# A change to a kernel

A Trainium2 kernel in raw Bass. Each change is traced through the code before it is run; then its result is given, and at the end why.

## The inputs

From the reference program:

~~~python
D_MODEL = 1024
BATCH = 1
SEQ = 512
DEPTH = 1
MEM_LEN = 256
RMS_EPS = 1e-6
RW_HEADS = 8
RW_HEAD_DIM = 64
RW_WIDTH = RW_HEADS * RW_HEAD_DIM
DECAY_LORA = 64
AAA_LORA = 64
LNX_EPS = 64e-5
L2_EPS = 1e-12
SW_HEADS = 8
SW_KV_HEADS = 2
SW_GROUP = SW_HEADS // SW_KV_HEADS
SW_HEAD_DIM = 64
SW_WIDTH = SW_HEADS * SW_HEAD_DIM
SW_KV_WIDTH = SW_KV_HEADS * SW_HEAD_DIM
WINDOW = 128
BLOCK = 128
ROPE_THETA = 10000.0
NEG_INF = -1e30
X_HEADS = 4
X_HEAD_DIM = 128
X_WIDTH = X_HEADS * X_HEAD_DIM
N_BRANCHES = 3
IN_SPLITS = (RW_WIDTH, RW_WIDTH, RW_WIDTH, DECAY_LORA, AAA_LORA, RW_WIDTH,
             SW_WIDTH, SW_KV_WIDTH, SW_KV_WIDTH, SW_WIDTH,
             X_WIDTH, X_WIDTH,
             N_BRANCHES * D_MODEL)
IN_WIDTH = sum(IN_SPLITS)
N_MEM = 256
A_HEADS = 8
HEAD_DIM = 64
A_WIDTH = A_HEADS * HEAD_DIM
IDX_HEADS = 4
IDX_DIM = 64
TOPK_MAX = 256
Q_BLOCK = 128
B_GROUPS = 8
B_WIDTH = D_MODEL - A_WIDTH
CONV_B_WIDTH = 31
MIX_WIDTH = A_WIDTH + B_WIDTH
D_FF = 2816
def setup_inputs(seed=0):
    out = dict(first_inputs(seed))
    for name, value in second_inputs(seed + 1).items():
        if name != "x":
            out[name + "_2"] = value
    return out
def setup_inputs(seed=0):
    import zlib
    import numpy as np
    out = dict(_drawn_inputs(seed))
    spreads = {}
    factors = {'mem_norm_g': 8.0,
     'w2': 3.443,
     'a0': 2.819,
     'k_k': 3.345,
     'lnx_g': 2.698,
     'lnx_b': 8.0,
     'q_norm_g': 8.0,
     'k_norm_g': 8.0,
     'sinks': 8.0,
     'xq_norm_g': 8.0,
     'xk_norm_g': 8.0,
     'norm_mix_g_2': 3.431,
     'conv_b_b_2': 3.574,
     'ln_b_g_2': 5.698,
     'ln_b_b_2': 7.142,
     'norm_cross_g_2': 8.0,
     'norm_mem_g_2': 8.0,
     'norm_ffn_g_2': 3.988,
     'ffn_conv_b_2': 6.032,
     'norm_final_g_2': 2.952}
    for name, (base, spread) in spreads.items():
        noise = np.random.default_rng([zlib.crc32(name.encode()), seed]).standard_normal(out[name].shape)
        drawn = base * np.exp(spread * noise) if base else spread * noise
        out[name] = __import__('jax').numpy.asarray(drawn.astype(out[name].dtype))
    for name, factor in factors.items():
        out[name] = (out[name] * factor).astype(out[name].dtype)
    return out
~~~

## The kernel

This version passes the check below. Parts that the changes do not touch are left out, as marked.

~~~python
import math
from contextlib import ExitStack
import numpy as np
import concourse.bass as bass
from concourse import mybir
P = 128
T = 512
NT = T // P
D = 1024
KD = D // P
M = 256
HD = 64
C = 64
# ... lines 14 to 17 left out
SEL = NT - 1
# ... lines 19 to 26 left out
COLS = {}
# ... lines 28 to 37 left out
for _name, _n in (("ones", P), ("head_ones", P), ("ident", P), ("ident64", HD), ("rot2", P),
# ... lines 39 to 42 left out
def constants():
# ... lines 44 to 52 left out
    put("ident64", np.concatenate([np.eye(HD)] * 2))
# ... lines 54 to 67 left out
    def chunks(m):
        return np.concatenate([m[s * C:(s + 1) * C, s * C:(s + 1) * C] for s in range(2)]) * 1.0
# ... lines 70 to 72 left out
    put("inclT", ((row <= col) & (row // C == col // C)) * 1.0)
    after = np.where(col > row, MASKED, 0.0)
    put("causal", np.concatenate([np.zeros((P, P)), after], 1))
    put("band", np.concatenate([np.where(col > row, 0.0, MASKED), after], 1))
    put("restart", np.broadcast_to((np.arange(T) % C != 0) * 1.0, (P, T)))
    return c
class Signal:
    def __init__(self, sem):
        self.sem, self.n = sem, 0
    def inc(self, ins):
        ins.then_inc(self.sem, 1)
        self.n += 1
def build(nc, xt, memt, mem2t, weights, cols_d, cst_d, wa2_d, pos_d, pos2_d, out_d):
# ... lines 86 to 90 left out
    ADD, SUB, MUL, MAX, MIN = ALU.add, ALU.subtract, ALU.mult, ALU.max, ALU.min
    with ExitStack() as ctx:
# ... lines 93 to 107 left out
        arena = sb("arena", [P, ARENA])
# ... lines 109 to 130 left out
        skd, sv = take(2, T), take(NT, P)
# ... lines 132 to 145 left out
        AK = take(8, C)
        WU = take(8, P)
        pair_of_chunks = WU.rearrange("p a b -> p (a b)")
        AB, XX = (pair_of_chunks[:, i * 8 * C:(i + 1) * 8 * C].rearrange("p (a b) -> p a b", a=8) for i in range(2))
        XT, YT = take(8, C), take(8, C)
        ML = take(2, 8, C)
# ... lines 152 to 156 left out
        def heads_of(a):
            return a.rearrange("p b (i t) -> p b i t", i=4)
        first_tile = [b_.rearrange("p (b i) t -> p b i t", b=2) for b_ in (AB, XX, XT, YT)]
        second_tile = [[four(a) for a in (sq[:, 2], sq[:, 3], late[:, 0], late[:, 1])],
                       [heads_of(a[:, i:i + 2, 0:2 * P]) for a in (kk, bb) for i in (0, 2)]]
        AB_, XX_, XT_, YT_ = ([[first_tile[n], second_tile[p_][n]] for p_ in range(2)] for n in range(4))
        ML_ = [ML[:, i].rearrange("p (b i) t -> p b i t", b=2) for i in range(2)]
# ... lines 164 to 175 left out
        vwi = take(NT, 68)
# ... lines 177 to 238 left out
        v_done, v_read = signal("vbank_done"), signal("vbank_read")
        a_done, a_read = signal("abank_done"), signal("abank_read")
        o_done, o_read = signal("obank_done"), signal("obank_read")
# ... lines 242 to 250 left out
        bias_ready, exp_done, p_ready, pt_ready = (signal(n) for n in ("bias_ready", "exp_done", "p_ready", "pt_ready"))
        tm_ready, ml_ready, wu_ready, state_ready, y_ready = (signal(n) for n in (
            "tm_ready", "ml_ready", "wu_ready", "state_ready", "y_ready"))
        xx_ready, xt_ready = signal("first_xx_ready"), signal("xt_ready")
        xx_next = signal("xx_of_next_level_ready")
# ... lines 256 to 291 left out
        stage("attention fill", *[A8] * (4 + 4 + 8 + 4))
        QUARTERS = (("dve", 0), ("dve", KD), ("dve", 0), ("dve", KD))
        stage("gates", *[*QUARTERS, V4, V4] * len(GATES))
        GATE_SETS = len(GATES)
# ... lines 296 to 320 left out
        FILL1 = stage_groups("attention fill", "gates")
        CROSSKV = [(who, n or KD) for who, n in stage_groups("cross kv", "conv norm")]
        GATED = [("dve", 4), ("dve", 4), ("dve", 4), ("act", 2), ("dve", 4), ("dve", 4)] * GATE_SETS
# ... lines 324 to 412 left out
        def window_jobs():
            jobs = []
            for b in range(NT):
                k0 = max(b - 1, 0) * P
                nk = (b + 1) * P - k0
                for kv in range(2):
                    for u_ in range(2):
                        rows, pairs = slice(64 * u_, 64 * u_ + 64), slice(2 * kv, 2 * kv + 2)
                        score = [[(memq[rows, 2 * kv + i, tok(b)], skd[rows, kv, k0:k0 + nk])] for i in range(2)]
                        pv = [(lambda o, rows=rows: o[rows, 0:2 * P],
# ... lines 423 to 425 left out
                        head = COLS["sinks"][0] + 4 * kv + u_
                        jobs.append((nk, HD ** -0.5, score, mask, cols[:, head:head + 3:2], pv,
                                     lambda o, rows=rows: o[rows, 0:2 * P].rearrange("p (i t) -> p i t", i=2),
                                     yb[rows, pairs, tok(b)], yb[rows, pairs, tok(b)]))
# ... lines 430 to 440 left out
        def sparse_jobs():
            jobs = []
            for b in range(NT):
# ... lines 444 to 446 left out
                for p0 in range(0, 4, n):
                    for u_ in range(2):
                        rows, pairs = slice(64 * u_, 64 * u_ + 64), slice(p0, p0 + n)
                        score = [[(q2[rows, p0 + i, tok(b)], kd[rows, 0:nk])] for i in range(n)]
                        pv = [(lambda o, rows=rows, n=n: o[rows, 0:n * P],
                               [(vwi[:, s, 0:HD], lambda pt, s=s, n=n: pt[:, n * s * P:n * (s + 1) * P]) for s in range(nk // P)])]
                        jobs.append((nk, HD ** -0.5, score, mask, None, pv,
                                     lambda o, rows=rows, n=n: o[rows, 0:n * P].rearrange("p (i t) -> p i t", i=n),
                                     mix[rows, pairs, tok(b)], None))
# ... lines 456 to 468 left out
        def paired_with(j, first):
            return j >= first and (j - first) % 2 == 0
        def scored_in(i, n, first):
            return [j for j in (i,) if j < min(n, first)] + [j for j in (i, i + 1) if paired_with(i, first) and j < n]
        def weighed_in(i, n, first):
            return [j for j in (i - 3,) if 0 <= j < first and j < n] + [
                j for j in (i - 4, i - 3) if paired_with(i - 4, first) and j < n]
        def taken_in(i, n, first):
            return [j for j in (i - 4,) if 0 <= j < first and j < n] + [
                j for j in (i - 5, i - 4) if paired_with(i - 5, first) and j < n]
        LAST_HALVES = [(KD - 2, slice(0, HT)), (KD - 1, slice(HT, T)), (KD - 2, slice(HT, T)), (KD - 1, slice(0, HT))]
        SCALED_BY_POOL = (6, 7)
        MEM_ORDER = (4, 5, 6, 7, 0, 1, 2, 3)
        v_of_jobs = []
        P_BEFORE = 8 + 16
        O_BEFORE = P_BEFORE + (2 * 5 + 2 * (2 + 2 + 2) + 2) * (NT // 2)
        KK_AT = 8
        KK_TILES = {9: (0, 1, 2), 10: (3,)}
        TANH_AT = (11, 17, 20, 23)
        KEYS_AT = (13, 18, 21, 24)
        APPLY_AT = (15, 19, 22, 25)
        MIXED = [(lwa, 12)] + [(k[:, i, :], 4 + i) for i in range(4)] + [
            (dst[:, i, :], m + i) for i in range(4) for dst, m in ((r, 0), (v, 8))]
        SPLIT = 18
        POOL_TAPS = TAPS - 1 + SPLIT - 1
        def even_fills(i):
            return 1, 1, 1
        def sparse_fills(i):
            return (1, 1, 1) if i % 2 == 0 else (1, 0, 1)
        def issued(fills, i):
            return sum(sum(fills(k)) for k in range(i + 1))
        SIDE = {"b": lambda b, i: b, "i": lambda b, i: i % 2, "s": lambda b, i: b ^ (i % 2)}
        CROSSED = ("b", "i", "b", "i", "s", "b")
        TURNED = ("s", "s", "s", "b", "i")
        def place(kind, b, i):
            return {"b": 4 * b + i, "i": 4 * (i % 2) + 2 * (i // 2) + b, "s": 4 * (b ^ (i % 2)) + i}[kind]
        def head_at(kind, at):
            return [(b, i) for b in range(2) for i in range(4) if place(kind, b, i) == at][0]
        block = ctx.enter_context(nc.Block())
        @block.tensor
        def _(pe):
# ... lines 510 to 699 left out
            def fill(work, pairs=1):
                for _ in range(pairs):
                    next(work, None)
# ... lines 703 to 708 left out
            def dense_tokens_pairs(src, tiles, n=P, normed=False, order=range(KD)):
                o = dense_bank()
                w = [weight() for _ in range(KD)]
                for t in range(tiles):
                    for i, c in enumerate(order):
# ... lines 714 to 716 left out
                        if t == tiles - 1 and i == KD - 1:
# ... lines 718 to 733 left out
            def dense_tokens(src, tiles, n=P):
                for _ in dense_tokens_pairs(src, tiles, n):
                    pass
            rings = {"v": (2, v_done, v_read), "a": (4, a_done, a_read), "o": (6, o_done, o_read)}
            def take_bank(kind):
                b0, done, read = rings[kind]
                n = state[kind]
                state[kind] += 1
# ... lines 742 to 744 left out
            def take_pair(kind):
                _, _, read = rings[kind]
                n = state[kind]
                state[kind] += 2
                if n:
                    pe.wait_ge(read.sem, n)
                return {"v": vpair, "a": apair, "o": opair}[kind]
            def norm_sums(ones, norms, tiles, n=T, first=0):
                for i in range(norms):
                    o = take_bank("a")
                    for c in range(tiles):
                        state["sq"] += 1
                        pe.wait_ge(sq_ready.sem, state["sq"])
                        s = slot(first + i * tiles + c)
                        last = mm(o[:, 0:n], ones, s[:, 0:n], start=c == 0, stop=c == tiles - 1)
                    a_done.inc(last)
# ... lines 761 to 764 left out
            def single(kind, lhsT, rhs, n=T):
                o = take_bank(kind)
                rings[kind][1].inc(mm(o[:, 0:n], lhsT, rhs, start=True, stop=True))
            att = {"p": 0, "pt": 0}
            def attention(jobs, work=iter(()), fills=even_fills, inject={}, first=99):
# ... lines 770 to 784 left out
                def weighed(js):
# ... lines 786 to 795 left out
                    for last in lasts:
                        o_done.inc(last)
                for i in range(n + 3):
                    ready = weighed_in(i, n, first)
                    scores(scored_in(i, n, first))
                    fill(work, fills(i)[0])
                    if len(ready) == 2 and first:
                        weighed(ready)
                    if 2 <= i <= n + 1:
# ... lines 805 to 814 left out
                        a_done.inc(last)
                    fill(work, fills(i)[1])
                    if len(ready) == 1 or ready and not first:
                        weighed(ready)
                    fill(work, fills(i)[2])
# ... lines 820 to 848 left out
            fill(work, 7 + 2)
            norm_sums(con("ones"), 2, 1, M)
            fill(work)
            norm_sums(con("ones"), 2, 1, M, first=2)
            fill(work, 4 + 7 + 2)
            norm_sums(con("ones"), 2, 1)
            fill(work)
            norm_sums(con("ones"), 2, 1, first=2)
            fill(work, 4 + 7 + 4)
            finish(work)
            work = stream([hs])
            fill(work, 2)
# ... lines 861 to 863 left out
            work = dense_tokens_pairs(h, NT)
            fill(work, 2)
            norm_sums(con("head_ones"), 2, 1, first=2)
            fill(work, 4)
# ... lines 868 to 901 left out
            def chunk_gram(t, o, slot_, lhs, rhs):
                last = [None, None]
                for hd, i, p0, _ in heads:
                    at = (4 * slot_ + i) * C
                    for c in range(2):
                        cols_ = tok(2 * t + c, C)
                        last[hd % 2] = mm(o[64 * c:64 * c + 64, hd % 2, at:at + C], lhs[p0:p0 + 64, i, cols_],
                                          rhs[p0:p0 + 64, i, cols_], start=True, stop=True)
                return last
            def crossed_gram(t, o, lhs, rhs):
                for hd, i, p0, _ in heads:
                    if hd % 2:
                        for c in range(2):
                            cols_ = tok(2 * t + c, C)
                            last = mm(o[64 - 64 * c:128 - 64 * c, 1, (4 + i) * C:(5 + i) * C], lhs[p0:p0 + 64, i, cols_],
                                      rhs[p0:p0 + 64, i, cols_], start=True, stop=True)
                return last
            def quad_products(o, banks, lhs, rhs, rows_in, rows_out, n=C, slot_=0):
                last = [None, None]
                for q in range(4):
                    at = 4 * slot_ * C + q * n
                    for c in range(2):
                        for side in range(2):
                            b, i = head_at(banks, 4 * side + q)
                            k0, m0 = (64 * (c ^ (SIDE[rows](b, i) if rows else 0)) for rows in (rows_in, rows_out))
                            last[side] = mm(o[m0:m0 + 64, side, at:at + n], lhs(b, i)[k0:k0 + 64, :],
                                            rhs(b, i)[k0:k0 + 64, :], start=True, stop=True)
                return last
            def of(buf, kind="b"):
                return lambda b, i: buf[:, place(kind, b, i), :]
            def head(buf, kind="b"):
                return lambda b, i: buf[:, place(kind, b, i) // 4, place(kind, b, i) % 4, :]
            def transposed(t, src):
# ... lines 935 to 937 left out
                a_done.inc(last)
            def inverse_grams(t):
                o = take_pair("o")
# ... lines 941 to 943 left out
                for ins in last:
                    o_done.inc(ins)
                o = take_pair("v")
                v_done.inc(chunk_gram(t, o, 0, bb, kk)[0])
                v_done.inc(crossed_gram(t, o, bb, kk))
            def rb_gram(t):
                o = take_pair("o")
                for ins in gram(t, o, bb, r):
                    o_done.inc(ins)
            def rk_gram(t):
                o, done = (take_pair("v"), v_done) if t % 2 == 0 else (take_pair("o"), o_done)
                for ins in gram(t, o, k, r):
                    done.inc(ins)
            def keys_by_values(t):
                pe.wait_ge(ak_ready.sem, t + 1)
                pe.wait_ge(tm_ready.sem, 4 * t + 2)
                o = take_pair("a")
                for ins in quad_products(o, "b", of(AK), lambda b, i: vT[:, tok(2 * i + b, HD)], None, "b"):
                    a_done.inc(ins)
            def weighted(t):
                pe.wait_ge(xt_ready.sem, 12 * (t // 2) + 11 + t % 2)
                pe.wait_ge(av_ready.sem, t + 1)
                o = take_pair("a")
                for ins in quad_products(o, "b", head(XT_[t // 2][t % 2], TURNED[4]), of(aT), "b", None, P):
                    a_done.inc(ins)
            def outputs_and_states(t):
# ... lines 970 to 983 left out
                o = take_pair("o")
# ... lines 985 to 992 left out
                for ins in last:
                    o_done.inc(ins)
                o = take_pair("v")
# ... lines 996 to 1001 left out
                for ins in last:
                    v_done.inc(ins)
            def state_products(cc):
# ... lines 1005 to 1007 left out
                for hd in range(8):
                    i, p0 = hd // 2, 64 * (hd % 2)
                    last = mm(o[p0:p0 + 64, i * C:(i + 1) * C], s[p0:p0 + 64, i * HD:(i + 1) * HD],
                              r[p0:p0 + 64, i, tok(cc, C)], start=True, stop=True)
                v_done.inc(last)
                if cc < 7:
                    o = take_bank("v")
                    for hd in range(8):
                        i, p0 = hd // 2, 64 * (hd % 2)
                        last = mm(o[p0:p0 + 64, i * HD:(i + 1) * HD], MT[p0:p0 + 64, cc % 2, i * HD:(i + 1) * HD],
                                  s[p0:p0 + 64, i * HD:(i + 1) * HD], start=True, stop=True)
                    v_done.inc(last)
            for p in range(NT // 2):
                t0, t1 = 2 * p, 2 * p + 1
                inverse_grams(t0)
                if p == 0:
                    pe.wait_ge(o_read.sem, gates_from)
                fill(work, 8)
                inverse_grams(t1)
# ... lines 1027 to 1070 stand in the diff
                transposed(t1, kk)
                transposed(t1, v)
                fill(work, 8)
                transposed(t1, bb)
                transposed(t1, k)
                pe.wait_ge(mn_ready.sem, t0 + 1)
                if t0:
                    state_products(2 * t0)
                rb_gram(t1)
                keys_by_values(t1)
                fill(work, 4)
                state_products(2 * t0 + 1)
                rk_gram(t1)
                weighted(t1)
                fill(work, 4)
                outputs_and_states(t1)
                fill(work, 8)
                if p:
                    finish(work)
                    last_fill = plain_sets("gates a", 4)
                    pe.wait_ge(o_read.sem, state["o"])
                pe.wait_ge(mn_ready.sem, t1 + 1)
                state_products(2 * t1)
                if p:
                    fill(last_fill)
                else:
                    fill(work, 4)
                state_products(2 * t1 + 1)
            fill(last_fill)
            for i in range(4):
                pe.wait_ge(lnx_ready.sem, 1)
                single("v", con("head_ones"), rwy[:, i, :])
                fill(last_fill)
            fill(last_fill)
            pe.wait_ge(v_read.sem, state["v"])
            fill(last_fill, 2)
            bufs["lo"] = gn_sq
            norm_sums(con("head_ones"), 2, 1)
            fill(last_fill)
# ... lines 1110 to 1123 left out
            pe.wait_ge(v_read.sem, state["v"])
            pe.wait_ge(o_read.sem, state["o"])
# ... lines 1126 to 1128 left out
            dense_tokens(h, NT, 68)
# ... lines 1130 to 1133 left out
            fill(work, 2)
            pe.wait_ge(dense_act.sem, reads("act", start["index"] + 2))
            single("v", con("rot2"), kraw)
            fill(work, 2)
            pe.wait_ge(rope_done.sem, 6 + 3)
            for t in range(SEL):
                nk = (2 + t) * P
                for hd in range(4):
                    p0 = 64 * (hd % 2)
                    single("a", qi[p0:p0 + 64, hd // 2, tok(1 + t)], kid[p0:p0 + 64, 0:nk], nk)
                    fill(work, hd % 2)
            fill(work, 22)
            pe.wait_ge(dense_act.sem, reads("act", start["front"] + 7))
            for i in range(4):
                single("v", con("rot2"), q2[:, i, :])
                fill(work)
# ... lines 1150 to 1173 left out
            pe.wait_ge(o_read.sem, state["o"])
            pe.wait_ge(v_read.sem, state["v"])
# ... lines 1176 to 1210 left out
            fast_stage("cross o", oc, lambda: pe.wait_ge(o_read.sem, state["o"] - 2), lambda: pe.wait_ge(o_read.sem, state["o"]))
# ... lines 1212 to 1293 left out
            a_done.inc(last)
            assert state["group"] == len(groups) and state["block"] == nblocks
        @block.scalar
        def _(act):
# ... lines 1298 to 1305 left out
            st = {"dense": 0, "a": 0, "norm": 0, "th": 0, "p": 0, "pt": 0, "gate": 0, "tap": 0, "product": 0, "scaled": 0,
                  "o": O_BEFORE}
            mine = [g for g, (w, _) in enumerate(groups) if w == "act"]
            def do(ins, sig=act_chain):
                sig.inc(ins)
                act.wait_ge(sig.sem, sig.n)
            def do_at(ins, sig, count):
                ins.then_inc(sig.sem, 1)
# ... lines 1314 to 1319 left out
            def a_in():
                st["a"] += 1
                act.wait_ge(a_done.sem, st["a"])
# ... lines 1323 to 1343 left out
            def norms(srcs, tiles, ln_scale, eps, out_bias="zero", n=T, scales=None, refined=False, after=None, preload=False):
# ... lines 1345 to 1348 left out
                norm_rinv(len(srcs) // tiles, ln_scale, eps, out_bias, n, refined)
            def silu_in(dst):
# ... lines 1351 to 1354 left out
                do(fn(dst, o[:, :], ACT.Copy, scale=0.5))
# ... lines 1356 to 1361 left out
            def copy_dense(dst, src, **kw):
                do(fn(dst, src, ACT.Copy, **kw), dense_act)
            def raw_tile(n):
# ... lines 1365 to 1367 left out
                do(fn(raw[:, n % 2, 1:T + 1], o[:, :], ACT.Copy), raw_ready)
# ... lines 1369 to 1374 left out
            def read_through(reading, stage_, pairs):
                while reading["done"] < through(stage_, pairs):
                    if stage_[reading["done"]][0] == "act":
                        reading["todo"].pop(0)()
                    reading["done"] += 1
            def attention(jobs, stage_=(), todo=(), fills=even_fills, before={}, first=99, outputs=False):
# ... lines 1381 to 1383 left out
                reading = {"done": 0, "todo": list(todo)}
                for i in range(n + 3 if outputs else n + 2):
                    read_through(reading, stage_, issued(fills, i - 2))
                    if i in before:
                        before[i]()
                    if outputs and 1 <= i <= n:
# ... lines 1390 to 1394 left out
                        for u_ in range(U):
                            pb = bufs["att"][0][:, s, u_ * nk:(u_ + 1) * nk]
                            ins = fn(pb, pb, ACT.Copy, scale=small[:, s, 8 + u_:9 + u_])
                            if u_ < U - 1:
                                do(ins)
                            else:
                                do_at(ins, p_ready, P_BEFORE + st["scaled"])
# ... lines 1402 to 1417 left out
                    if 2 <= i <= n + 1:
# ... lines 1419 to 1421 left out
                        if outputs and i >= 4:
                            act.wait_ge(o_done.sem, o_base + i - 3 + paired_with(i - 4, first))
                        elif st["pt"] > 2:
                            act.wait_ge(o_done.sem, st["pt"] - 2 + (i >= 4 and paired_with(i - 4, first)))
                        w = len(score) * nk
                        do(fn(bufs["att"][1][:, (st["pt"] - 1) % 2, 0:w], o[:, 0:w], ACT.Copy), pt_ready)
                        a_read_inc()
                        read_through(reading, stage_, issued(fills, i - 1) + fills(i)[0])
                    for j in taken_in(i + 1, n, first) if outputs else ():
                        view, dst = jobs[j][6:8]
                        st["o"] += 1
                        act.wait_ge(o_done.sem, st["o"] + paired_with(j, first))
                        do_at(fn(dst, view(bank[6 + (st["o"] - 1) % 2]), ACT.Copy), o_read, st["o"])
                read_through(reading, stage_, 4 * len(stage_))
            def a_read_inc(n=1):
                act.sem_inc(a_read.sem, n)
                a_read.n += n
            def a_pair():
                st["a"] += 2
                act.wait_ge(a_done.sem, st["a"])
                return apair
            def token_rows(dst):
                do(fn(dst, a_in()[:, :], ACT.Copy), tm_ready)
                a_read_inc()
            def crossed(dst, src):
                do(fn(dst[:, 0:4], src[:, :, 0], ACT.Copy))
                do(fn(dst[0:64, 4:8], src[64:128, :, 1], ACT.Copy))
                do(fn(dst[64:128, 4:8], src[0:64, :, 1], ACT.Copy), tm_ready)
# ... lines 1450 to 1502 left out
            copy_dense(sv, dense_in()[:, :].rearrange("p (s d) -> p s d", s=NT))
# ... lines 1504 to 1512 left out
            def decay_tanh(i):
# ... lines 1514 to 1519 left out
                a_read_inc()
                o = a_in()
                do(fn(E[5], o[:, :], ACT.Tanh, bias=col("a0", i, of=half), scale=0.5), decay_th)
                a_read_inc()
# ... lines 1524 to 1539 left out
            reading = {"done": 0, "todo": [gate] * GATE_SETS}
            act.wait_ge(o_read.sem, 24)
            def keys_and_values(t):
                if t:
                    act.wait_ge(mn_ready.sem, t)
                crossed(aT[:, :, 0:HD], a_in()[:, :].rearrange("p (i b d) -> p i b d", i=4, b=2))
                a_read_inc()
                token_rows(vT)
            def weighted_values():
                o = a_pair()
                do(fn(aT.rearrange("p (b i) d -> p b i d", b=2)[:, :, :, HD:P],
                      o[:, :, 0:4 * HD].rearrange("p b (i d) -> p b i d", i=4), ACT.Copy), av_ready)
                a_read_inc(2)
            def weights_out():
# ... lines 1554 to 1571 stand in the diff
                weights_out()
                read_through(reading, GATED, u0 + 30)
                keys_and_values(2 * p + 1)
                token_rows(bT)
                token_rows(kT)
                read_through(reading, GATED, u0 + 34)
                weighted_values()
                read_through(reading, GATED, u0 + 36)
                weights_out()
                read_through(reading, GATED, u0 + 42)
            read_through(reading, GATED, GATE_PAIRS * GATE_SETS)
            act.wait_ge(lnx_ready.sem, 5)
            bufs["lo"] = gn_sq
# ... lines 1585 to 1608 left out
            copy_dense(vwi, dense_in()[:, 0:NT * 68].rearrange("p (t d) -> p t d", t=NT))
# ... lines 1610 to 1613 left out
            def glu_value(i):
                do(fn(ga[:, i % 2], dense_in()[:, :], ACT.Copy), glu_ready)
                dense_act_inc()
            def taps(n):
                while n and st["tap"] < TAPS + SPLIT:
# ... lines 1619 to 1623 left out
                    else:
# ... lines 1625 to 1627 left out
                        do(fn(cprod[:, k % 4], u[:, i, w:w + T], ACT.Copy, scale=weight_), tap_ready)
# ... lines 1629 to 1631 left out
            def relus(t):
                nk = (2 + t) * P
                for hd in range(4):
# ... lines 1635 to 1639 left out
                    a_read_inc()
# ... lines 1641 to 1692 left out
            do(fn(gpad[:, 1, 2:T + 2], dense_in()[:, :], ACT.Copy), ffn_g)
            dense_act_inc()
            def copy_p1(n):
# ... lines 1696 to 1698 left out
                do(fn(p1_sbuf, set_banks(n)[0][:, 0:HT], ACT.Copy), p1_copied)
# ... lines 1700 to 1732 left out
        def _(dve):
# ... lines 1734 to 1743 left out
            def do(ins, sig=dve_chain):
                sig.inc(ins)
                dve.wait_ge(sig.sem, sig.n)
            def signal_now(sig):
                dve.sem_inc(sig.sem, 1)
                sig.n += 1
            def tt(out, a, b, op, sig=dve_chain):
                do(V.tensor_tensor(out, a, b, op), sig)
# ... lines 1752 to 1757 left out
            def copy(out, a, sig=dve_chain):
                do(V.tensor_copy(out, a), sig)
# ... lines 1760 to 1768 left out
            def read_through(reading, stage_, pairs):
                while reading["done"] < through(stage_, pairs):
                    f = reading["todo"].pop(0)
                    if f is not None:
                        f()
                    reading["done"] += 1
# ... lines 1775 to 1797 left out
            def angles(src, name, sig, which, raw_=tmp[:, 0], out=trig, parts=(0, 1)):
                if 0 in parts:
                    dve.wait_ge(src.sem, 16)
                    copy(tmp[:, 1], raw_.bitcast(i32))
# ... lines 1802 to 1814 left out
            def apply_norm(g, n=T, tiles=KD, src=x, dst=h):
                ri = rinv_in(0, n)
                for i in range(tiles):
                    stt(dst[:, i, :], src[:, i, :], col(g, i), ri, MUL, MUL, h_ready if dst is h else dve_chain)
                signal_now(norm_applied)
            def scaled_start(dst0, dst1):
# ... lines 1821 to 1829 left out
                signal_now(norm_applied)
# ... lines 1831 to 1846 left out
            def rope_key_sums():
                halves_ = slice(0, HD), slice(HD, P)
                for s in (1, 0):
                    own, other = halves_[s], halves_[1 - s]
                    tt(tmp[own, 0], tmp[own, 0], tmp[own, 1], ADD)
                    copy(skd[own, s, :], tmp[own, 0])
                    copy(skd[other, s, :], tmp[own, 0], rope_done)
            def rope(dst, src):
                tt(tmp[:, 0], src, trig[:, 1], MUL)
                o = v_in()
                tt(tmp[:, 1], o[:, :], trig[:, 0], MUL, v_read)
                tt(dst, tmp[:, 0], tmp[:, 1], ADD, rope_done)
            def rope_keys():
                tt(tmp[:, 0], kraw, trig[:, 1], MUL)
                o = v_in()
                tt(tmp[:, 1], o[:, :], trig[:, 0], MUL, v_read)
                for dst, rows in ((kid, slice(64, 128)), (kd, slice(0, 64))):
                    for u_ in range(2):
                        tt(dst[64 * u_:64 * u_ + 64, :], tmp[rows, 0], tmp[rows, 1], ADD, rope_done if u_ else dve_chain)
            def attention(jobs, stage_=(), todo=(), fills=even_fills, after={}, first=99, outputs=True, later={}):
                n = len(jobs)
                reading = {"done": 0, "todo": list(todo)}
                def counted_by_act(sig):
                    sig.n += 1
                def scored(j):
# ... lines 1872 to 1881 left out
                    else:
                        for u_ in range(U):
                            part = slice(u_ * nk, (u_ + 1) * nk)
                            do(V.tensor_tensor_reduce(bufs["att"][0][:, s, part], o[:, part], mask, 1.0, TAKEN, ADD, MAX,
                                                      mx[:, u_:u_ + 1]), v_read if u_ == U - 1 else dve_chain)
# ... lines 1887 to 1891 left out
                for i in range(n + 4):
                    read_through(reading, stage_, issued(fills, i - 2))
                    if i == first and i:
                        dve.wait_ge(exp_done.sem, st["att"])
                        signal_now(v_read)
                    for j in scored_in(i, n, first):
                        scored(j)
                    if 1 <= i <= n and outputs:
# ... lines 1900 to 1904 left out
                        if mask is None and i != first:
                            signal_now(v_read)
# ... lines 1907 to 1913 left out
                    for j in taken_in(i, n, first):
                        if not outputs:
                            st["o"] += 1
                            counted_by_act(o_read)
# ... lines 1918 to 1920 left out
                        dve.wait_ge(o_done.sem, st["o"] + paired_with(j, first))
                        o = view(bank[6 + (st["o"] - 1) % 2])
                        if gate is None:
                            copy(dst, o, o_read)
                        else:
                            tt(dst, o, gate, MUL, o_read)
# ... lines 1927 to 1937 left out
                read_through(reading, stage_, 4 * len(stage_))
# ... lines 1939 to 1962 left out
            signal_now(norm_applied)
# ... lines 1964 to 1986 left out
            def plain_take(name, n, dst):
# ... lines 1988 to 1994 left out
                copy(p1_sbuf, a[:, 0:HT])
# ... lines 1996 to 2009 left out
            early, late_ = ([h[:, c0:c0 + 4, t0:t0 + HT] for c0 in (0, 4)] for t0 in (0, HT))
# ... lines 2011 to 2044 left out
            def kk_apply(tiles):
                for i in tiles:
# ... lines 2047 to 2049 left out
            def decay_sums(i):
# ... lines 2051 to 2055 left out
                sums = E[1].rearrange("p (c t) -> p c t", t=C)
                tt(gexp[:, i, 0:7], sums[:, 0:7, C - 1], sums[:, 0:7, C // 2 - 1], SUB)
                tt(gexp[:, i, 0:7], gexp[:, i, 0:7], sums[:, 1:8, C // 2 - 1], ADD)
                tt(E[2].rearrange("p (c t) -> p c t", t=C), sums, sums[:, :, C // 2 - 1:C // 2].broadcast_to([P, T // C, C]), SUB)
# ... lines 2060 to 2068 left out
            def decay_apply(i):
# ... lines 2070 to 2076 left out
                tt(bonus[:, i, :], o[:, :], v[:, i, :], MUL, v_read)
                signal_now(head_done)
# ... lines 2079 to 2085 left out
            for i, tiles in KK_TILES.items():
                after[i] = lambda tiles=tiles: kk_apply(tiles)
# ... lines 2088 to 2094 left out
            def first_quarter():
                a, b = halves_of(dense_in())
                copy(c21, a)
# ... lines 2098 to 2107 left out
            def last_quarter():
                a, _ = halves_of(dense_in())
                tt(c12, c12, a, ADD, dense_dve)
                signal_now(gate_summed)
# ... lines 2112 to 2120 left out
            reading = {"done": 0, "todo": [f for n in range(GATE_SETS) for f in (
                first_quarter, second_quarter, third_quarter, last_quarter,
                lambda n=n: gated(n, 0), lambda n=n: gated(n, 1))]}
            def v_pair():
                st["v"] += 2
                dve.wait_ge(v_done.sem, st["v"])
                return vpair
            def o_pair():
                st["o"] += 2
                dve.wait_ge(o_done.sem, st["o"])
                return opair
# ... lines 2132 to 2135 left out
            def mask_by_bank(name, i=0):
                return con(name, i, C).unsqueeze(1).unsqueeze(1).broadcast_to([P, 2, 4, C])
            def chunk_product(o, slot_):
                return o[:, :, 4 * slot_ * C:4 * (slot_ + 1) * C].rearrange("p b (i t) -> p b i t", i=4)
            masked = four(tmp[:, 0])
            sums_made = [0]
            def next_sums(n):
                for _ in range(n):
                    if sums_made[0] < 4 * min(n_set[0] + 1, GATE_SETS):
                        fast_weights("gates", sums_made[0] // 4, (sums_made[0] % 4,))
                        sums_made[0] += 1
            def take_inverse_grams(p, i):
                AB, XX, XT = AB_[p][i], XX_[p][i], XT_[p][i]
                o = o_pair()
                if p:
                    dve.wait_ge(ml_ready.sem, 10 * p)
                    dve.wait_ge(wu_ready.sem, 2 * p)
                tt(masked, chunk_product(o, 0), mask_by_bank("level0"), MUL)
                tt(XX, masked, mask_by_bank("ident64"), ADD, xx_ready)
                if i == 0:
                    tt(by_bank(AK), chunk_product(o, 1), mask_by_bank("strictC"), MUL, ak_ready)
                signal_now(o_read)
                signal_now(o_read)
                o = v_pair()
                tt(AB, chunk_product(o, 0), mask_by_bank("strictC"), MUL, ab_ready)
                for b, part in enumerate((o[:, 0, 0:4 * C], o[:, 1, 4 * C:8 * C])):
# ... lines 2162 to 2167 stand in the diff
                signal_now(o_read)
                signal_now(o_read)
            def take_rk(t):
                o, read = (v_pair(), v_read) if t % 2 == 0 else (o_pair(), o_read)
                tt(RK.rearrange("p b (i t) -> p b i t", i=4), o.rearrange("p b (i t) -> p b i t", i=4),
                   con("inclT").unsqueeze(1).unsqueeze(1).broadcast_to([P, 2, 4, P]), MUL, rkb_ready)
                signal_now(read)
                signal_now(read)
            def take_outputs(t):
                rs = r[:, :, tok(t)]
                o = v_in()
                tt(rs, rs, o.rearrange("p (i t) -> p i t", i=4), ADD, v_read)
                o = v_in()
                copy(rwy[:, :, tok(t)], o.rearrange("p (i t) -> p i t", i=4), v_read)
                o = o_pair()
                tt(MT.rearrange("p c (i d) -> p c i d", i=4), o[:, :, 0:4 * HD].rearrange("p c (i d) -> p c i d", i=4),
                   con("ident64", 0, HD).unsqueeze(1).unsqueeze(1).broadcast_to([P, 2, 4, HD]), ADD)
                if t % 2 == 0:
                    tt(by_bank(AK), chunk_product(o, 1), mask_by_bank("strictC"), MUL, ak_ready)
                signal_now(o_read)
                signal_now(o_read)
                o = v_pair()
                copy(NN, o[:, :, 0:4 * HD], v_read)
                signal_now(v_read)
                signal_now(mn_ready)
            def take_states(cc):
                c = cc % 2
                src = NN[:, c]
                if cc:
                    o = v_in()
                    ys = rwy[:, :, tok(cc, C)]
                    tt(ys, ys, o[:, 0:4 * C].rearrange("p (i t) -> p i t", i=4), ADD, v_read)
                    if cc < 7:
                        o = v_in()
                        tt(tmp[:, 2, 0:4 * HD], o[:, 0:4 * HD], NN[:, c], ADD, v_read)
                        src = tmp[:, 2, 0:4 * HD]
                if cc < 7:
                    tt(St[:, (cc + 1) % 2].rearrange("p (i d) -> p i d", i=4), src.rearrange("p (i d) -> p i d", i=4),
                       gexp[:, :, cc:cc + 1].broadcast_to([P, 4, HD]), MUL, state_ready)
            next_sums(2)
            for p in range(NT // 2):
                t0, t1, u0 = 2 * p, 2 * p + 1, 44 * p
                take_inverse_grams(p, 0)
                if p == 0:
                    dve.wait_ge(silu_done.sem, 12)
                    next_sums(2)
# ... lines 2214 to 2238 stand in the diff
                take_outputs(t0)
                next_sums(2)
                read_through(reading, GATED, u0 + 34)
                take_states(2 * t0)
                take_rb()
                next_sums(2)
                read_through(reading, GATED, u0 + 36)
                take_states(2 * t0 + 1)
                take_rk(t1)
                next_sums(2)
                read_through(reading, GATED, u0 + 38)
                next_sums(2)
                take_outputs(t1)
                next_sums(2)
                read_through(reading, GATED, u0 + 42)
                take_states(2 * t1)
                next_sums(2)
                take_states(2 * t1 + 1)
                read_through(reading, GATED, u0 + (44 if p == 0 else 42))
                next_sums(1)
            read_through(reading, GATED, GATE_PAIRS * GATE_SETS)
            signal_now(lnx_ready)
            fast_weights("gates a", 0)
            for i in range(4):
                o = v_in()
                stt(rwy[:, i, :], o[:, :], -1.0 / HD, rwy[:, i, :], MUL, ADD, v_read)
                signal_now(lnx_ready)
# ... lines 2266 to 2295 left out
            def fast_take(name, n):
# ... lines 2297 to 2302 left out
                copy(p1_sbuf, a[:, 0:HT])
# ... lines 2304 to 2369 left out
            for t in range(NT):
# ... lines 2371 to 2407 left out
            def conv_centre():
# ... lines 2409 to 2411 left out
                signal_now(dense_dve)
# ... lines 2413 to 2450 left out
            after[2] = lambda: (queries(FAST - 1), signal_now(norm_applied), fast_weights("cross o", 0, [2]))
# ... lines 2452 to 2514 left out
            def take_down(j):
# ... lines 2516 to 2536 left out
                signal_now(dense_dve)
# ... lines 2538 to 2540 left out
            h4 = [h[:, c0:c0 + 4, t0:t0 + HT] for c0 in (0, 4) for t0 in (0, HT)]
# ... lines 2542 to 2588 left out
        def _(pool):
            G = nc.gpsimd
            def do(ins, sig=pool_chain):
                sig.inc(ins)
                pool.wait_ge(sig.sem, sig.n)
# ... lines 2594 to 2602 left out
            for p in range(NT // 2):
                for l in range(1, 6):
                    for i in range(2):
# ... lines 2606 to 2608 left out
                        if n > 2:
                            pool.wait_ge(y_ready.sem, n - 2)
                        lev = con("levelT", l, C).unsqueeze(1).unsqueeze(1).broadcast_to([P, 2, 4, C])
                        do(G.tensor_tensor(ML_[i], AB_[p][i], lev, MUL), ml_ready)
# ... lines 2613 to 2663 left out
def kernel(**inputs):
# ... lines 2665 to 2667 left out
    def tiles(m):
# ... lines 2669 to 2726 left out
    arrays = {
        "xt": tiles(a["x"][0]), "memt": tiles(a["mem"][0]), "mem2t": tiles(a["mem_2"][0]),
# ... lines 2729 to 2739 left out
~~~

## The check

Each version is built for the chip and then run in the instruction-level simulator with its race detector on. The run must end, and the outputs must be finite and agree with the reference within bounds. A version can fail by a data race, a semaphore race, a deadlock, NaN or inf, wrong values, a read of memory that it has not written, or a refusal by the build. The simulator fills memory that was never written with NaN and refuses most reads of bytes that still belong to an earlier tile.

## Change 1, to the kernel above

~~~diff
--- before.py
+++ after.py
@@ -1027,44 +1027,52 @@
                 transposed(t0, kk)
                 transposed(t0, v)
                 fill(work, 8)
-                for l in range(1, 6):
-                    rows, next_rows, turned = CROSSED[l - 1], CROSSED[l], TURNED[l - 1]
-                    xx_kind, xt_kind = (CROSSED[l - 2], TURNED[l - 2]) if l > 1 else ("b", "b")
-                    if l == 1:
-                        rb_gram(t0)
-                    if l == 2:
-                        keys_by_values(t0)
+                def new_left(l, tiles):
+                    rows = CROSSED[l - 1]
                     o = take_pair("v")
-                    for i in range(2):
+                    for i in tiles:
                         pe.wait_ge(ml_ready.sem, 10 * p + 2 * (l - 1) + i + 1)
                         if l == 1:
                             pe.wait_ge(xx_ready.sem, 2 * p + i + 1)
                         else:
                             pe.wait_ge(xx_next.sem, 8 * p + 2 * (l - 2) + i + 1)
-                        last = quad_products(o, rows, head(ML_[i]), head(XX_[p][i], xx_kind), None, rows, slot_=i)
+                        xx = head(XX_[p][i], CROSSED[l - 2] if l > 1 else "b")
+                        last = quad_products(o, rows, head(ML_[i]), xx, None, rows, slot_=i)
                     for ins in last:
                         v_done.inc(ins)
-                    fill(work, 4)
+                def new_right(kind, l, i):
+                    rows, turned = CROSSED[l - 1], TURNED[l - 1]
+                    yt = head(YT_[p][i], rows)
+                    old = head(XT_[p][i], TURNED[l - 2] if l > 1 else "b")
+                    o = take_pair(kind)
+                    pe.wait_ge(y_ready.sem, 10 * p + 2 * (l - 1) + i + 1)
+                    pe.wait_ge(xt_ready.sem, 12 * p + 2 * (l - 1) + i + 1)
+                    if kind == "a":
+                        for ins in quad_products(o, rows, old, yt, rows, None, slot_=i):
+                            a_done.inc(ins)
+                    else:
+                        for ins in quad_products(o, turned, yt, old, rows, CROSSED[l], slot_=i):
+                            o_done.inc(ins)
+                rb_gram(t0)
+                new_left(1, (0, 1))
+                keys_by_values(t0)
+                fill(work, 4)
+                new_right("a", 1, 0)
+                new_right("o", 1, 0)
+                fill(work, 4)
+                for l in range(2, 6):
+                    new_left(l, (0,))
+                    new_right("a", l - 1, 1)
+                    new_right("o", l - 1, 1)
+                    new_left(l, (1,))
                     if l < 5:
-                        o = take_pair("a")
-                        for i in range(2):
-                            pe.wait_ge(y_ready.sem, 10 * p + 2 * (l - 1) + i + 1)
-                            pe.wait_ge(xt_ready.sem, 12 * p + 2 * (l - 1) + i + 1)
-                            last = quad_products(o, rows, head(XT_[p][i], xt_kind), head(YT_[p][i], rows), rows, None, slot_=i)
-                        for ins in last:
-                            a_done.inc(ins)
-                    o = take_pair("o")
-                    for i in range(2):
-                        pe.wait_ge(y_ready.sem, 10 * p + 2 * (l - 1) + i + 1)
-                        pe.wait_ge(xt_ready.sem, 12 * p + 2 * (l - 1) + i + 1)
-                        last = quad_products(o, turned, head(YT_[p][i], rows), head(XT_[p][i], xt_kind), rows, next_rows, slot_=i)
-                    for ins in last:
-                        o_done.inc(ins)
-                    if l == 5:
-                        rk_gram(t0)
-                    fill(work, 4)
+                        new_right("a", l, 0)
+                    new_right("o", l, 0)
                     if l in (2, 3):
                         transposed(t0, bb if l == 2 else k)
+                    fill(work, 8)
+                new_right("o", 5, 1)
+                rk_gram(t0)
                 weighted(t0)
                 fill(work, 4)
                 outputs_and_states(t0)
@@ -1554,18 +1562,21 @@
                 o = a_pair()
                 do(fn(WU.rearrange("p (b i) d -> p b (i d)", b=2), o[:, :, :], ACT.Copy), wu_ready)
                 a_read_inc(2)
+            def new_xx(p, i):
+                o = a_pair()
+                do(fn(XX_[p][i], heads_of(o[:, :, 4 * i * C:4 * (i + 1) * C]), ACT.Copy), xx_next)
+                a_read_inc(2)
             for p in range(NT // 2):
                 u0 = 44 * p
                 keys_and_values(2 * p)
                 read_through(reading, GATED, u0 + 8)
-                for l in range(1, 6):
-                    if l == 2:
-                        weighted_values()
+                weighted_values()
+                new_xx(p, 0)
+                read_through(reading, GATED, u0 + 12)
+                for l in range(2, 6):
+                    new_xx(p, 1)
                     if l < 5:
-                        o = a_pair()
-                        for i in range(2):
-                            do(fn(XX_[p][i], heads_of(o[:, :, 4 * i * C:4 * (i + 1) * C]), ACT.Copy), xx_next)
-                        a_read_inc(2)
+                        new_xx(p, 0)
                     if l in (2, 3):
                         token_rows(bT if l == 2 else kT)
                     read_through(reading, GATED, u0 + 8 + 4 * l)
@@ -2162,6 +2173,17 @@
                     tt(masked[:, b], part.rearrange("p (i t) -> p i t", i=4),
                        con("levelT", 0, C).unsqueeze(1).broadcast_to([P, 4, C]), MUL, v_read)
                 tt(XT, masked, mask_by_bank("ident64"), ADD, xt_ready)
+            def take_left(p, tiles):
+                o = v_pair()
+                for i in tiles:
+                    tt(YT_[p][i], chunk_product(o, i), mask_by_bank("ident64"), ADD, y_ready)
+                signal_now(v_read)
+                signal_now(v_read)
+            def take_right(p, i):
+                o = o_pair()
+                copy(XT_[p][i], chunk_product(o, i), xt_ready)
+                signal_now(o_read)
+                signal_now(o_read)
             def take_rb():
                 o = o_pair()
                 tt(RB, o.rearrange("p b (i t) -> p (b i) t", i=4), each_head("inclT", P), MUL, rb_ready)
@@ -2214,25 +2236,24 @@
                 read_through(reading, GATED, u0 + 4)
                 next_sums(2)
                 take_inverse_grams(p, 1)
-                for l in range(1, 6):
+                read_through(reading, GATED, u0 + 8)
+                take_left(p, (0, 1))
+                take_rb()
+                next_sums(1)
+                read_through(reading, GATED, u0 + 10)
+                take_right(p, 0)
+                next_sums(1)
+                for l in range(2, 6):
+                    take_left(p, (0,))
+                    take_right(p, 1)
                     read_through(reading, GATED, u0 + 4 + 4 * l)
-                    o = v_pair()
-                    for i in range(2):
-                        tt(YT_[p][i], chunk_product(o, i), mask_by_bank("ident64"), ADD, y_ready)
-                    signal_now(v_read)
-                    signal_now(v_read)
-                    if l == 1:
-                        take_rb()
+                    take_left(p, (1,))
+                    take_right(p, 0)
                     next_sums(1)
                     read_through(reading, GATED, u0 + 6 + 4 * l)
-                    o = o_pair()
-                    for i in range(2):
-                        copy(XT_[p][i], chunk_product(o, i), xt_ready)
-                    signal_now(o_read)
-                    signal_now(o_read)
-                    if l == 5:
-                        take_rk(t0)
                     next_sums(1)
+                take_right(p, 1)
+                take_rk(t0)
                 read_through(reading, GATED, u0 + 28)
                 next_sums(2)
                 read_through(reading, GATED, u0 + 30)
~~~

### Trace

1. Hunks in diff order.
 - PE: the five-level loop becomes `new_left` (v pair, banks 2-3) and `new_right("a"/"o", l, i)` (banks 4-5, 6-7). Tile 0's left product of level l now runs ahead of tile 1's right products of level l-1. `rb_gram`, `keys_by_values`, the two `transposed` and `rk_gram` keep a place in the order, and fills become 4, 4, then 8 per level.
 - ACT: `new_xx(p, i)` reads one a pair per tile and writes `XX_[p][i]`, signalling `xx_next`; `weighted_values` comes before the first one.
 - DVE helpers: `take_left` (v pair to YT, `y_ready`) and `take_right` (o pair to XT, `xt_ready`).
 - DVE loop: reordered to match, with `take_rb`, `take_rk`, `next_sums` and `read_through` moved.

2. a ring, PE against ACT. PE after kk and v: keys_by_values, a(1,0); l=2: a(1,1), a(2,0), T bb; l=3: a(2,1), a(3,0), T k; l=4: a(3,1), a(4,0); l=5: a(4,1). ACT: `weighted_values`, xx0; l=2: xx1, xx0, bT; l=3: xx1, xx0, kT; l=4: xx1, xx0; l=5: xx1. The two lists agree entry by entry. Each pair gives two `a_done` increments (`last` has two entries) and takes `a_read_inc(2)`. T bb changes the parity of the count at which a pair starts; `take_pair` waits for `read >= n`, so everything earlier is read, and both banks are used whichever the parity. The bank choice inside `take_bank` is left out.

3. v and o rings. PE v: left(1,both), then left(l,0), left(l,1) for l=2..5, then `rk_gram(t0)`, even so on v. DVE: `take_left(p,(0,1))`, then (0,), (1,) per level, then `take_rk(t0)`. PE o after the grams: rb, o(1,0), o(1,1), o(2,0), ..., o(4,1), o(5,0), o(5,1). DVE: `take_rb`, right 0, then right 1, right 0 four times, then right 1. Equal. Each take signals its read twice, matching the advance by 2.

4. Semaphore values, p=0. `y_ready` increments in the order (1,0),(1,1),(2,0),..., so (l,i) is number 2(l-1)+i+1, the value `new_right` waits for. `xt_ready` gets 1 and 2 from `take_inverse_grams`, 3 for (1,0), 4 for (1,1), up to 12 for (5,1); `new_right(3,1)` waits for 2*2+1+1=6, which is (2,1). `xx_next`: (1,0)=1, (1,1)=2, ..., (4,1)=8; left(5,1) waits for 2*3+2=8. For p=1 the offsets 10, 8 and 12 equal the per-pair totals. `weighted(t0)` waits for 11, that is (5,0), and `weighted(t1)` for 12.

5. Can the split let a buffer be overwritten early?
 - YT[i] at level l+1 is written after v_done of left(l+1,i), issued after a(l,i) and o(l,i) on PE. The Trainium skill says MATMULs start and complete in program order, so both reads have ended.
 - XT[i] at level l is written after o_done of o(l,i); a(l,i), the other reader, is issued earlier.
 - XX[i] is written after a_done of a(l,i); left(l,i) is issued before that, since a(l,i) itself waits for its y.
 - ML[i] for number n is written after `y_ready` n-2, the same tile one level earlier; y is signalled only after v_done of that tile's product. Previously y(l,0) followed both products; now left(l,0)'s own two `last` increments precede it, which suffices. None of these is overwritten early.

6. Shapes and kinds. `new_left` writes slot i through `slot_=i`, and `take_left` reads `chunk_product(o, i)`; `new_xx` reads columns 256i to 256i+256. `old` uses TURNED[l-2] or "b", XX uses CROSSED[l-2] or "b", and the o product goes out with CROSSED[l], l at most 5 of six entries. These are the removed arguments. `left(1,(0,1))` keeps the last of i=1, as before. VectorE takes one PSUM input per instruction, and the ScalarE copy keeps the old operands.

7. Deadlock in the first trips? PE: rb, left(1), kbv, then a(1,0) waits for y 1 and xt 1. DVE takes left(1) before rb, both already issued. o(1,0) needs rb read: DVE does `take_rb` next. A middle trip, l=3: left(3,0) needs xx(2,0), done by ACT in l=2, and v_read of left(2,1). a(2,1) needs T bb read, which ACT does before `read_through`, and y(2,1). o(2,1) needs o(2,0) read, the DVE step before left(3,0). left(3,1) needs left(3,0) read and xx(2,1). a(3,0) needs a(2,1) read and y(3,0); o(3,0) needs o(2,1) read, which DVE does before its dense reads. Every requirement has an issued producer. The last, o(5,1), needs o(5,0) read, before DVE's read at 26.

8. Could the dense fills close a cycle? A DVE unit is two fills: 16 fills precede `u0 + 8`. After levels 1 to 5 the fills stand at 12, 16, 20, 24, 28, as before. DVE at level l calls read `u0+4+4l` after right(l-1,1): PE had filled 4+4l before that level. Its read `u0+6+4l` comes after right(l,0), and PE's fill of 8 follows at once without needing level l+1. Counted in these units of two fills, groups end at 2, 4, 6, 7, 9, 11, 13, 15. Assuming two dense banks, the group starting at 7 needs the one ending at 6 read: DVE's read of `u0 + 8`, before level 1. That from 9 needs the one ending at 7, read by DVE at `u0 + 8` too. That from 11 needs 9 (level 1, read of `u0 + 10`), and that from 13 needs 11 (level 2, read of `u0 + 12`). No cycle there.

9. Weight sums: `next_sums` still runs ten times in the loop, keeping its order against the reads. Near the end the final one now precedes `take_rk`. One difference remains: PE's fill to 28 now comes before o(5,1) and `rk_gram`, so it cannot lean on the `next_sums(2)` after read 28. By then the sums through read 26 exist. Which sum a fill from 26 to 28 needs is in left-out lines; the printed counts show no demand beyond those made.

10. `weighted_values` earlier: `keys_by_values` waits `ak_ready` t+1 and `tm_ready` 4t+2, both produced by DVE's tile-0 grams and ACT's `keys_and_values`. aT's upper columns were last read by the previous tile's `weighted`, covered by `act.wait_ge(mn_ready.sem, t)`. WU, which holds tile 0's AB and XX, is written only by `weights_out` after weighted(t0), after left(5,0) and its `ml_ready` wait. This holds.

11. Weighing: no fault found. The riskiest new access is ACT overwriting `XX_[p][0]` while tile 1 lags, closed by a_done of a(l,0) following left(l,0) in PE order. The remaining doubt is the fill schedule in unseen lines. The forecast is that the version passes.

Verdict before the run: it passes the check (chance of passing: 85 in 100).

### Result

The version failed with a data race.

~~~text
RaceCondition: Single-core race (core 0)
WRITE(arena) without proper synchronization with prior op READ(arena) which is PE instruction #3223, but this WRITE is only synchronized with PE instructions through #3220.
Prior Instruction I-4165 :  PE Matmult wait:S[obank_read]>=92 out=[dt.float32@opair_set:[[1024, 64], [1, 256]]] in=[dt.float32@arena_set+25480:[[32768, 128], [1, 256]], dt.float32@arena_set+14336:[[32768, 128], [1, 64]]] start_tensor_calc=True stop_tensor_calc=True tile_size=(128, 64) tile_position=(0, 0)  update:S[obank_done]++1
Current Instruction I-7699 : ACT Activation wait:S[obank_done]>=74 out=[dt.float32@arena_set+25480:[[32768, 128], [1, 256]]] in=[dt.float32@apair_set+512:[[1024, 128], [1, 256]], 0, 1, 0] func=ActivationFunctionType.Copy  update:S[pt_ready]++1
~~~

## Trying a fix

The message shows an ACT copy into the weights buffer (`pt_ready`) waiting for `obank_done` at 74, while PE #3223, a matmul reading those bytes, waits for `obank_read` at 92; ACT is ordered only through #3220. ACT starts its o count at `O_BEFORE`: 24 + (2 * 5 + 12 + 2) * 2 = 72. The 2 * 5 counts one o pair per level. With `new_right("o", l, i)` called once per tile, ten pairs advance the ring in each trip: 24 + (20 + 12 + 2) * 2 = 92, the PE's number. For the first pair of jobs ACT therefore waits for 72 + 1 + 1 = 74 instead of 94, already reached in the chunk stage. The base must count ten pairs; it also numbers ACT's o reads, so mending single waits would not do.

~~~diff
--- before.py
+++ after.py
@@ -482,5 +482,5 @@
         v_of_jobs = []
         P_BEFORE = 8 + 16
-        O_BEFORE = P_BEFORE + (2 * 5 + 2 * (2 + 2 + 2) + 2) * (NT // 2)
+        O_BEFORE = P_BEFORE + (2 * 10 + 2 * (2 + 2 + 2) + 2) * (NT // 2)
         KK_AT = 8
         KK_TILES = {9: (0, 1, 2), 10: (3,)}
~~~

`O_BEFORE` becomes 92, so the reported copy waits for 94, after both products of the first pair of jobs, and ACT's output reads count from the true base. It rises by 20, an even number, so `bank[6 + (st["o"] - 1) % 2]` still names the same bank. The other printed ring counts advance where their pairs are taken. The remaining risk is a fixed v or a count in a left-out line, or a later fault hidden by this one; neither seems likely. Chance of passing: 88 in 100.

The patched version passed the check.

The run bears out 92 as the base: with `O_BEFORE` corrected the race is gone, and the version passes (it was not run on a chip). The patch cures the fault and gives up nothing of the change. Reading the reported wait as 72 + 1 + 1, and the repaired one as 94, rests on left-out lines: the assignment of `o_base` and the value of `first`. The try states both as fact.

## Why change 1 failed

The deciding rule comes from the code: a wait value on a semaphore that only counts up is an absolute count of every earlier increment. An engine that starts from a precomputed base depends on the work of other engines before it. Until the change, one o pair per level made the constant true, and the later copies waited for the right products. A chip is exposed too: the Trainium skill's overview calls unsynchronised concurrent access between engines a real hazard. Damage there was not run.

The trace in hindsight. Step 3 went wrong by omission. It closed with "Equal. Each take signals its read twice, matching the advance by 2." That compares the order inside the changed loop and never totals the o ring. Step 4 did total `y_ready`, `xt_ready` and `xx_next` per pair of tiles, but not `obank_done`. The assumption was that every engine counts o pairs as it takes them. That holds for PE's `state[kind]` and DVE's `o_pair`, but ACT takes none in this phase and starts from the constant.

The printed lines showed it: `O_BEFORE` contains `2 * 5`, `st` holds `"o": O_BEFORE`, and `act.wait_ge(o_done.sem, st["o"] + paired_with(j, first))` uses it. Step 11's "no fault found", with its remaining doubt placed in the fills, looked in the wrong place. The order checks in step 2 and the overwrite checks of YT, XT, XX and ML in step 5 stand on recount.

To carry over. When a change alters how many times a shared semaphore is incremented, total its increments over the phase and compare with every precomputed base count, such as `O_BEFORE`, that later waits on any engine start from. Matching producer and consumer order inside the changed loop does not check this.
